# A change to a kernel

A Trainium2 kernel in raw Bass. Each change is traced through the code before it is run; then its result is given, and at the end why.

## The inputs

From the reference program:

~~~python
D_MODEL = 1024
BATCH = 1
SEQ = 256
DEPTH = 1
D_MIX = D_MODEL
D_CONV = D_MIX // 2
CONV_GROUPS = 8
D_GLA = D_MIX - D_CONV
GLA_HEADS = 4
HEAD_V = D_GLA // GLA_HEADS
HEAD_K = HEAD_V // 2
D_GLA_K = GLA_HEADS * HEAD_K
GATE_RANK = 16
GATE_NORMALIZER = 16.0
CHUNK = 64
D_FF = 2816
CONV_WIDTH = 3
EPS = 1e-6
SPLIT_SIZES = (D_CONV, D_CONV, D_CONV,
               D_GLA_K, D_GLA_K, D_GLA, D_GLA,
               GATE_RANK, GATE_RANK)
D_IN = sum(SPLIT_SIZES)
QBLK = 128
P_DIM = 256
MLA_HEADS = 8
Q_LORA = 256
KV_LORA = 128
NOPE_D = 64
ROPE_D = 32
V_D = 64
ROPE_THETA = 10000.0
ML_HEADS = 4
ML_HD = 128
ML_W = ML_HEADS * ML_HD
CONV_K = 4
MIX_W = MLA_HEADS * V_D + ML_W
IN_W = Q_LORA + KV_LORA + ROPE_D + ML_W + ML_W + ML_HEADS + ML_HEADS
N_GROUPS = 4
EXPERTS_PER_GROUP = 8
N_EXPERTS = N_GROUPS * EXPERTS_PER_GROUP
TOP_K = 2
D_EXPERT = 256
MOE_BLK = 128
_drawn_inputs = setup_inputs
def setup_inputs(seed=0):
    out = dict(first_inputs(seed))
    for name, value in second_inputs(seed + 1).items():
        if name != "x":
            out[name + "_2"] = value
    return out
def setup_inputs(seed=0):
    import zlib
    import numpy as np
    out = dict(_drawn_inputs(seed))
    spreads = {}
    factors = {'gate_bias_fwd': 2.871,
     'gate_bias_bwd': 2.804,
     'q_norm_g_2': 8.0,
     'kv_norm_g_2': 7.984,
     'conv_b_2': 3.882,
     'b_igate_2': 64.0,
     'mh_norm_g_2': 13.791,
     'ml_skip_2': 24.863,
     'b_router_group_2': 64.0,
     'b_router_expert_2': 42.057,
     'norm_ple_g_2': 64.0,
     'norm_ffn_g_2': 6.189}
    for name, (base, spread) in spreads.items():
        noise = np.random.default_rng([zlib.crc32(name.encode()), seed]).standard_normal(out[name].shape)
        drawn = base * np.exp(spread * noise) if base else spread * noise
        out[name] = jnp.asarray(drawn.astype(out[name].dtype))
    for name, factor in factors.items():
        out[name] = (out[name] * factor).astype(out[name].dtype)
    return out
~~~

## The kernel

This version passes the check below. Parts that the changes do not touch are left out, as marked.

~~~python
from contextlib import ExitStack
import numpy as np
import concourse.bass as bass
from concourse import mybir
F32 = mybir.dt.float32
F32R = mybir.dt.float32r
BF16 = mybir.dt.bfloat16
I32 = mybir.dt.int32
ALU = mybir.AluOpType
ACT = mybir.ActivationFunctionType
AX = mybir.AxisListType.X
P = 128
SEQ = 256
TB = SEQ // P
D = 1024
KD = D // P
# ... lines 17 to 19 left out
CH = 64
# ... lines 21 to 30 left out
A_SCALE = 1.0 / float(np.sqrt(NOPE + ROPE))
THETA = 10000.0
# ... lines 33 to 42 stand in the diff
def build(nc, a, out):
    with ExitStack() as ctx:
        sems = {}
        STEPS = {
            "pe_mix1": (("lr_done", 1), ("q_done", 1), ("pre_done", 2), ("k_done", 1), ("v_done", 2), ("gc_done", 2),
                        ("gv_done", 2), ("gb_done", 2), ("go_done", 2), ("scores_done", 4), ("kot_done", 2),
# ... lines 49 to 68 left out
        for group, steps in STEPS.items():
            base = 0
# ... lines 71 to 75 left out
        def sig(name):
            name = shared[name][0] if name in shared else name
            if name not in sems:
                sems[name] = ctx.enter_context(nc.semaphore(name))
            return sems[name]
        def sb(name, shape, dt=F32):
            return ctx.enter_context(nc.sbuf_tensor(name, shape, dt))
        ps = ctx.enter_context(nc.psum_tensor("ps", [P, 8, 512], F32))
        x_tok = sb("x_tok", [P, TB, D])
        hn = sb("hn", [P, TB, D])
        hT = sb("hT", [P, KD, SEQ])
        W_at = nc.sbuf_base
        W = sb("W", [P, SLOTS * UNIT])
        junk = sb("junk", [P, D])
        gbc = sb("gbc", [P, D])
        ident = sb("ident", [P, P])
        ones = sb("ones", [P, P])
# ... lines 93 to 95 left out
        prow = sb("prow", [P, P])
        par = sb("par", [P, P])
# ... lines 98 to 104 stand in the diff
            return [nc.alloc_sbuf_tensor_at(f"{name}_{part}", [P, n], F32R, offset=base + 4 * (word + k * n)).ap()
                    for k, part in enumerate(("high", "low"))]
        def slot(n):
            s = (n % SLOTS) * UNIT
            return W[:, s:s + UNIT]
# ... lines 110 to 114 left out
        off = [0]
        def take(n):
            o = off[0]
            off[0] += n
            assert off[0] <= NAR, off
            return arena[:, o:o + n]
        def v3(t, a_):
            return t.rearrange("p (a b) -> p a b", a=a_)
# ... lines 123 to 153 left out
        off[0] = 0
# ... lines 155 to 161 left out
        off[0] = 4224
# ... lines 163 to 167 left out
        brt = take(36)
        bif = take(2)
# ... lines 170 to 176 stand in the diff
        ptok = v3(take(512), 2)
        off[0] += -(arena_at // 4 + off[0]) % 8
        KEEP = off[0]
        w_up_hl = [v4(t, 4, KD) for t in split_pair("w_up", arena_at, KEEP, 4096)]
        uact_hl = [v4(t, 2, 2) for t in split_pair("uact", arena_at, KEEP + 8192, 1024)]
        hT_hl = [v3(t, KD) for t in split_pair("hT", W_at, 0, 2048)]
        w_dn_hl = [v3(t, 2) for t in split_pair("w_down", W_at, UNIT, 2048)]
# ... lines 184 to 201 left out
        off[0] = 0
# ... lines 203 to 215 left out
        mmv = v3(small[:, 18:34], 8)
        mstd = small[:, 34:42]
# ... lines 218 to 245 stand in the diff
        w_in = a["w_in"][0].rearrange("(k p) n -> p k n", p=P)
        w_out = a["w_out"][0].rearrange("(k p) n -> p k n", p=P)
# ... lines 248 to 254 left out
        w_pg = a["w_ple_gate_2"][0].rearrange("(k p) n -> p k n", p=P)
        wA = W[:, 5 * UNIT:6 * UNIT][:, 0:KD * 416].rearrange("p (k n) -> p k n", k=KD)
        PAN = [W[:, s * UNIT:(s + 1) * UNIT].rearrange("p (k n) -> p k n", k=KD) for s in range(SLOTS)]
# ... lines 258 to 270 stand in the diff
        DN = [W[:, 4 * UNIT + s * 2048:4 * UNIT + (s + 1) * 2048].rearrange("p (i n) -> p i n", i=2) for s in (0, 1)]
        KV_AT = (((3, 0), (1, 0), (3, 256)), ((0, 0), (4, 0), (0, 256)))
# ... lines 273 to 276 left out
        def _(sp):
# ... lines 278 to 280 left out
            for n, (src, width) in enumerate(dense):
                if n == 1:
                    sp.wait_ge(sig("frow_landed"), 16)
                if n >= SLOTS:
                    sp.wait_ge(sig("panel_used"), n - SLOTS + 1)
                sp.dma_start(panel(n, width), src).then_inc(sig(f"landed{n % SLOTS}"), 16)
# ... lines 287 to 290 left out
            def load_up(i, s):
                for g in range(2):
                    sp.dma_start(U[s][:, :, g, :],
                                 w_up[:, :, bass.ds(i * 256 + g * D_FF, 256)]).then_inc(sig(f"up_landed{s}"), 16)
            def load_down(i, s):
                sp.dma_start(DN[s], w_down[:, bass.ds(i * 2, 2), :]).then_inc(sig(f"down_landed{s}"), 16)
# ... lines 297 to 323 left out
            sp.dma_start(PAN[0], w_in2[:, :, C2_XM:C2_XM + 512]).then_inc(sig("xm_landed"), 16)
            sp.dma_start(PAN[1], w_in2[:, :, C2_Z:C2_Z + 512]).then_inc(sig("zw_landed"), 16)
# ... lines 326 to 328 left out
            sp.dma_start(wm[:, 1], a["w_mk_2"][0].rearrange("h d e -> d h e")).then_inc(sig("wm_landed"), 16)
            sp.dma_start(wm[:, 2], a["w_mv_2"][0].rearrange("h d e -> d h e")).then_inc(sig("wm_landed"), 16)
# ... lines 331 to 375 stand in the diff
            sp.wait_ge(sig("stored"), 32)
        @block.gpsimd
        def _(pool):
            pool.memset(ident[:], 0.0).then_inc(sig("cleared"), 1)
            pool.memset(ones[:], 1.0).then_inc(sig("cleared"), 1)
# ... lines 381 to 387 left out
            pool.affine_select(out=ident[:], in_=ident[:], compare_op=ALU.not_equal, fill=1.0, base=0,
                               pattern=[[-1, P]], channel_multiplier=1).then_inc(sig("ident_ready"), 1)
            pool.memset(rmask.rearrange("p (c t) -> p c t", t=CH)[:, :, 0:1], 0.0).then_inc(sig("rmask_ready"), 1)
            pool.affine_select(out=mask2[:, 0, :], in_=mask2[:, 0, :], compare_op=ALU.is_ge, fill=0.0, base=0,
                               pattern=[[1, P]], channel_multiplier=-1).then_inc(sig("mask_cut"), 1)
            pool.affine_select(out=mask2[:, 1, :], in_=mask2[:, 1, :], compare_op=ALU.is_ge, fill=0.0, base=0,
                               pattern=[[-1, P]], channel_multiplier=1).then_inc(sig("mask_cut"), 1)
            pool.wait_ge(sig("mask_cut"), 2)
            pool.affine_select(out=mask2[:, :, 0:CH], in_=mask2[:, :, 0:CH], compare_op=ALU.is_ge, fill=0.0,
                               base=CH - 1, pattern=[[0, 2], [0, CH]], channel_multiplier=-1).then_inc(sig("mask_cut"), 1)
            pool.affine_select(out=mask2[:, :, CH:P], in_=mask2[:, :, CH:P], compare_op=ALU.is_ge, fill=0.0,
                               base=-CH, pattern=[[0, 2], [0, CH]], channel_multiplier=1).then_inc(sig("mask_cut"), 1)
# ... lines 400 to 405 left out
            for i in range(ROPE // 2):
                inv = float(np.float32(1.0) / np.float32(np.float32(THETA) ** (np.float32(2 * i) / np.float32(ROPE))))
# ... lines 408 to 414 stand in the diff
                               pattern=[[-1, 4], [0, P]], channel_multiplier=1).then_inc(sig("const2"), 1)
            pool.wait_ge(sig("const2"), 1)
            pool.affine_select(out=cmask[:, 0:P], in_=cmask[:, 0:P], compare_op=ALU.is_ge, fill=NEG, base=0,
                               pattern=[[1, P]], channel_multiplier=-1).then_inc(sig("const2"), 1)
            pool.wait_ge(sig("const2"), 2)
            pool.affine_select(out=ustrict, in_=ustrict, compare_op=ALU.is_gt, fill=0.0, base=0,
                               pattern=[[1, P]], channel_multiplier=-1).then_inc(sig("const2"), 1)
# ... lines 422 to 444 left out
        def _(act):
            def link(ins, count=[0]):
                count[0] += 1
                ins.then_inc(sig("act_chain"), 1)
                act.wait_ge(sig("act_chain"), count[0])
            act.dma_start(prow[0:NROW, :], a["rows"]).then_inc(sig("rows_landed"), 16)
            act.dma_start(frow3, a["conv_ffn"][0].rearrange("t (r c) -> r t c", c=P)).then_inc(sig("frow_landed"), 16)
            act.dma_start(gbc[:], a["norm_mix_post"][0:1, :].broadcast_to([P, D])).then_inc(sig("gbc_landed"), 16)
# ... lines 453 to 474 left out
            act.copy(lr[0:RANK], ps[0:RANK, 2, :].rearrange("p (d t) -> p d t", d=2)).then_inc(sig("lr_ready"), 1)
# ... lines 476 to 570 left out
            for h in range(2):
                act.wait_ge(sig("xm_done"), at("xm_done", h + 1))
                act.copy(xmT[:, 2 * h:2 * h + 2, 3:259], v3(ps[:, 6 + h, :], 2)).then_inc(sig("xm_ready"), 1)
            for h in range(2):
                act.wait_ge(sig("z2_done"), at("z2_done", h + 1))
                act.activation(szT[:, 2 * h:2 * h + 2, :], v3(ps[:, 2 + h, :], 2), ACT.Silu).then_inc(sig("sz_ready"), 1)
            for h in range(M_HEADS):
                act.wait_ge(sig("conv2_done"), at("conv2_done", h + 1))
                act.activation(xcT[:, h, :], xcT[:, h, :], ACT.Silu, bias=par_c("conv_b_2", h)).then_inc(sig("xc_ready"), 1)
            for hp in range(4):
                act.wait_ge(sig("qa_done"), at("qa_done", hp + 1))
                act.copy(qTa[0:64, 2 * hp:2 * hp + 2, :], v3(ps[0:64, 2 * (hp % 2), :], 2)).then_inc(sig("qn_ready"), 1)
            for hp in range(4):
                act.wait_ge(sig("ka_done"), at("ka_done", hp + 1))
                act.copy(kTa[0:64, 2 * hp:2 * hp + 2, :], v3(ps[0:64, 4 + hp, :], 2)).then_inc(sig("kn_ready"), 1)
            for b in range(TB):
                act.wait_ge(sig("v2_done"), at("v2_done", b + 1))
                act.copy(v2[:, b, :], ps[:, b, :]).then_inc(sig("v2_ready"), 1)
            act.wait_ge(sig("ucol_ready"), at("ucol_ready", 1))
            act.activation(ufl, ufl, ACT.Exp, scale=-1.0).then_inc(sig("floor_ready"), 1)
            for h in range(2):
                act.wait_ge(sig("mq_done"), at("mq_done", h + 1))
                act.copy(mqT[:, 2 * h:2 * h + 2, :], v3(ps[:, 6 + h, :], 2)).then_inc(sig("mq_ready"), 1)
            for h in range(2):
                act.wait_ge(sig("mk_done"), at("mk_done", h + 1))
                act.mul(mkT[:, 2 * h:2 * h + 2, :], v3(ps[:, h, :], 2), float(P) ** -0.5).then_inc(sig("mk_ready"), 1)
            for b in range(TB):
                act.wait_ge(sig("mv_done"), at("mv_done", b + 1))
                act.copy(vext[:, b, :, 0:128], v3(ps[:, 3 - b, :], 4)).then_inc(sig("mv_ready"), 1)
# ... lines 600 to 602 left out
            for i in range(2 * 4 + 2):
# ... lines 604 to 611 left out
                if 1 <= i <= 8:
# ... lines 613 to 616 left out
                    act.copy(PTs[(i - 1) % 2][:, 0:n, :], v3(ps[:, 2 + (i - 1) % 2, 0:n * P], n)).then_inc(sig("PTs_ready"), 1)
                if i >= 2 and i % 2 == 1:
                    hp = (i - 2) // 2
                    act.wait_ge(sig("pv_done"), i - 1)
                    act.copy(hT[:, hp, :], ps[:, 4 + hp % 2, 0:256]).then_inc(sig("at_ready"), 1)
            for h in range(M_HEADS):
                act.activation(xcT[:, h, :], xcT[:, h, :], ACT.Copy, scale=par_c("ml_skip_2", h)).then_inc(sig("skip_ready"), 1)
# ... lines 624 to 626 left out
            act.wait_ge(sig("gsub_ready"), at("gsub_ready", 1))
            act.activation(g4[1], g4[1], ACT.Exp).then_inc(sig("rt_exp"), 1)
# ... lines 629 to 660 stand in the diff
                    act.wait_ge(sig("pg_done"), 2 * b + half + 1)
                    act.activation(sgate[:, b, 512 * half:512 * half + 512], ps[:, 4 + 2 * b + half, :],
# ... lines 663 to 665 left out
        def _(dve):
            def link(ins, count=[0]):
                count[0] += 1
                ins.then_inc(sig("dve_chain"), 1)
                dve.wait_ge(sig("dve_chain"), count[0])
# ... lines 671 to 690 left out
            def post_norm(r):
                dve.wait_ge(sig("gbc_landed"), 16 * (r + 1))
                for b in range(TB):
# ... lines 694 to 698 left out
                    dve.tensor_tensor(x_tok[:, b, :], x_tok[:, b, :], hn[:, b, :], ALU.add).then_inc(sig("x_ready"), 1)
            norm(0, "norm_mix_pre")
            for d, name in enumerate(("gate_bias_fwd", "gate_bias_bwd")):
                dve.wait_ge(sig("pre_done"), at("pre_done", d + 1))
                dve.tensor_tensor(v3(zz[:, d, :], 2), v3(ps[:, 4 + d, :], 2),
                                  par_c(name, 0, 2).unsqueeze(2).broadcast_to([P, 2, SEQ]), ALU.add).then_inc(sig("z_ready"), 1)
# ... lines 705 to 719 left out
            dve.sem_inc(sig("rest_ready"), 1)
# ... lines 721 to 732 left out
            for tap in range(3):
                for t in range(4):
                    w = par_c("conv_a", 4 * tap + t)
                    src = mT[:, t, tap:tap + 256]
                    if tap == 0:
                        ins = dve.tensor_scalar(cv[:, t, :], src, w, None, ALU.mult)
                    else:
                        ins = dve.scalar_tensor_tensor(cv[:, t, :], src, w, cv[:, t, :], ALU.mult, ALU.add)
# ... lines 741 to 758 left out
            for k in range(3):
                dve.wait_ge(sig("kv_done"), at("kv_done", 3))
                for d in range(2):
                    bank, o = KV_AT[d][k]
                    kv = v3(ps[:, bank, o:o + 256], 2)
                    if k == 0:
                        ins = dve.tensor_copy(S_st[:, 3 * d], kv)
# ... lines 766 to 909 left out
            for hp in range(4):
                dve.wait_ge(sig("qa_done"), at("qa_done", hp + 1))
                bank = 2 * (hp % 2)
# ... lines 913 to 941 left out
            for i in range(9):
# ... lines 943 to 951 left out
                if i < 8 and i % 2 == 1:
# ... lines 953 to 962 left out
                    dve.tensor_tensor(hmt.rearrange("p b (h e) -> p b h e", h=4)[:, :, h, :], nd[:, :, 0:128],
                                      den.unsqueeze(2).broadcast_to([P, 2, P]), ALU.mult).then_inc(sig("hm_ready"), 1)
# ... lines 965 to 969 left out
            dve.sem_inc(sig("mvar_ready"), 1)
# ... lines 971 to 985 left out
            for b in range(TB):
                dve.wait_ge(sig("y2_done"), at("y2_done", b + 1))
                dve.tensor_tensor(x_tok[:, b, :], x_tok[:, b, :],
                                  ps[:, 4 + 2 * b:6 + 2 * b, :].rearrange("p a b -> p (a b)"), ALU.add).then_inc(sig("x_ready"), 1)
            norm(3, "norm_ffn_g_2")
            dve.memset(RK, -1.0).then_inc(sig("rt_clear"), 1)
            dve.memset(WK, 0.0).then_inc(sig("rt_clear"), 1)
# ... lines 993 to 1018 left out
            first_max(em, sm[2], e32[2], io32, N_EXP)
            dve.tensor_tensor(sm[4], sm[2], sm[1], ALU.subtract).then_inc(sig("msub_ready"), 1)
            dve.wait_ge(sig("rt_exp"), 2)
            link(dve.tensor_reduce(sm[5], g4[1], AX, ALU.add))
            link(dve.scalar_tensor_tensor(sm[5], sm[4], 1.0, sm[5], ALU.add, ALU.mult))
            link(dve.reciprocal(sm[6], sm[5]))
            link(dve.tensor_tensor(sm[7], sm[6], sm[4], ALU.mult))
# ... lines 1026 to 1089 stand in the diff
                                  ps[:, 4 + 2 * b:6 + 2 * b, :].rearrange("p a b -> p (a b)"), ALU.add).then_inc(sig("x_ready"), 1)
            norm(4, "norm_ple_g_2")
            for b in range(TB):
                dve.wait_ge(sig("pw_done"), b + 1)
                for half in range(2):
                    dve.wait_ge(sig("sgate_ready"), 2 * b + half + 1)
# ... lines 1096 to 1105 left out
        def _(pe):
# ... lines 1107 to 1123 left out
            def landed(n):
                pe.wait_ge(sig(f"landed{n % SLOTS}"), 16 * (n // SLOTS + 1))
# ... lines 1126 to 1190 left out
            for k in range(3):
                for d in range(2):
                    c = (k, 3 - k)[d]
                    b, r = c // 2, 64 * (c % 2)
                    bank, o = KV_AT[d][k]
# ... lines 1196 to 1251 left out
            def up(p, q):
# ... lines 1253 to 1260 left out
            def down(p, q):
# ... lines 1262 to 1321 left out
            pe.sem_inc(sig("xm_used"), 1)
# ... lines 1323 to 1330 left out
            pe.sem_inc(sig("zw_used"), 1)
# ... lines 1332 to 1334 left out
            for hp in range(4):
                bank = 2 * (hp % 2)
# ... lines 1337 to 1364 left out
            pe.sem_inc(sig("uq_used"), 1)
# ... lines 1366 to 1395 left out
            pe.sem_inc(sig("wm_used"), 1)
# ... lines 1397 to 1463 left out
            for b in range(TB):
                for half in range(2):
                    pe.wait_ge(sig(f"wo{half}_landed"), 16)
# ... lines 1467 to 1471 left out
            pe.sem_inc(sig("wo_used"), 1)
# ... lines 1473 to 1483 left out
            pe.matmul(ps[:, 3, 0:32], ustrict, e32[3][:, 0, :], start=True, stop=True)
            pe.matmul(ps[:, 3, 32:64], ones[:], e32[3][:, 0, :], start=True, stop=False)
            pe.matmul(ps[:, 3, 32:64], ustrict, e32[3][:, 1, :], start=False, stop=True)
            pe.matmul(ps[:, 3, 64:96], ones[:], e32[3][:, 0, :], start=True, stop=False)
            pe.matmul(ps[:, 3, 64:96], ones[:], e32[3][:, 1, :], start=False, stop=True).then_inc(sig("rank_done"), 1)
            pe.wait_ge(sig("x_ready"), 6)
# ... lines 1490 to 1583 stand in the diff
                        last = pe.matmul(ps[:, 2 * b + half, :], pT[:, k, b * P:(b + 1) * P], wple[:, k, 512 * half:512 * half + 512],
                                         start=(k == 0), stop=(k == 1))
# ... lines 1586 to 1600 stand in the diff
    import concourse.bacc as _bacc
    from concourse import mybir as _mybir
    from concourse.bass_utils import run_bass_kernel_spmd as _run
    nc = _bacc.Bacc("TRN2", target_bir_lowering=False, num_devices=1)
# ... lines 1605 to 1610 stand in the diff
        args[name] = nc.dram_tensor(f"in_{name}_dram", a.shape, _mybir.dt.from_np(a.dtype), kind="ExternalInput").ap()
    out = nc.dram_tensor("out_0_dram", (1, SEQ, D), F32, kind="ExternalOutput").ap()
# ... lines 1613 to 1615 left out
~~~

## The check

Each version is built for the chip and then run in the instruction-level simulator with its race detector on. The run must end, and the outputs must be finite and agree with the reference within bounds. A version can fail by a data race, a semaphore race, a deadlock, NaN or inf, wrong values, a read of memory that it has not written, or a refusal by the build. The simulator fills memory that was never written with NaN and refuses most reads of bytes that still belong to an earlier tile.

## Change 1, to the kernel above

~~~diff
--- before.py
+++ after.py
@@ -33,10 +33,16 @@
 M_HEADS = 4
 C2_KR, C2_XM, C2_Z, C2_I = QL + KVL, QL + KVL + ROPE, QL + KVL + ROPE + 512, QL + KVL + ROPE + 1024
 N_EXP, N_GRP, EPG, F_EXP = 32, 4, 8, 256
-NEP = N_EXP // 2
-CAP = 64
+COLS = 4
+CAP = P // COLS
+NGRP8 = N_EXP // COLS
+MAXR = SEQ // CAP
+UPC, DNC = 4, 2
+CPG = UPC + DNC
+NCHUNK = NGRP8 * CPG
 UNIT = 4096
 SLOTS = 6
+RING = SLOTS + 1
 ROWS = (("norm_mix_pre", 8), ("norm_ffn_pre", 8), ("conv_a", 12), ("gate_bias_fwd", 2), ("gate_bias_bwd", 2),
         ("gla_head_norm", 1), ("norm_mix_g_2", 8), ("q_norm_g_2", 2), ("kv_norm_g_2", 1), ("conv_w_2", 16),
         ("conv_b_2", 4), ("mh_norm_g_2", 4), ("ml_skip_2", 4), ("norm_ffn_g_2", 8), ("norm_ple_g_2", 8))
@@ -98,7 +104,7 @@
         stat = sb("stat", [P, 64])
         small = sb("small", [P, 48])
         cw = sb("cw", [P, 132])[:]
-        NAR = 18688
+        NAR = 19072
         arena_at = nc.sbuf_base
         arena = sb("arena", [P, NAR])
         def split_pair(name, base, word, n):
@@ -170,7 +176,7 @@
         invrow = take(32)
         sgn = take(1)
         icol = take(1)
-        iot = take(64)
+        iot = take(SEQ)
         ustrict = take(P)
         onesr = take(256)
         posi = onesr
@@ -218,28 +224,36 @@
         ang, angr = hmt[:, 0, 0:256], hmt[:, 0, 256:512]
         rtb = [hmt[:, 1, 0:512], hmt[:, 0, 0:512]]
         off[0] = 0
-        OH = [v3(take(256), 2) for _ in range(2)]
-        OHW = [v3(take(256), 2) for _ in range(2)]
-        SC = [take(256) for _ in range(2)]
-        aT = [v3(take(256), 2) for _ in range(2)]
-        sg = [take(256) for _ in range(2)]
-        atok = [take(256) for _ in range(2)]
-        rkp = [take(4) for _ in range(2)]
-        wkp = [take(4) for _ in range(2)]
+        OH = v3(take(256), 2)
+        OHW = v3(take(256), 2)
+        SC = take(256)
+        aT = v3(take(256), 2)
+        sg = take(256)
+        atok = take(256)
         off[0] = KEEP
-        xg = [v3(take(1024), KD) for _ in range(2)]
-        Yp = [v3(take(1024), 2) for _ in range(2)]
-        RK = take(64)
-        WK = take(64)
+        xg = v3(take(1024), KD)
+        Yp = v3(take(1024), 2)
+        RK = v3(take(64), 2)
+        WK = v3(take(64), 2)
         Lg = v3(take(72), 2)
         e32 = [v3(take(64), 2) for _ in range(6)]
         g4 = [v3(take(8), 2) for _ in range(4)]
         sm = [take(2) for _ in range(12)]
-        nrf = take(8)
-        nri = nrf[:, 4:5].bitcast(I32)
+        rcnt = take(8)
+        rgt = take(56)
+        rtab = take(16)
+        rint = take(16).bitcast(I32)
         pT = v3(take(512), 2)
         sgate = v3(take(2048), 2)
-        assert off[0] <= NAR, off
+        XSLOT = NAR - UNIT
+        assert off[0] <= XSLOT, off
+        def ring(n):
+            m = n % RING
+            return W[:, m * UNIT:(m + 1) * UNIT] if m < SLOTS else arena[:, XSLOT:XSLOT + UNIT]
+        def up_chunk(n):
+            return ring(n).rearrange("p (c k n) -> p c k n", c=COLS, k=2)
+        def down_chunk(n):
+            return ring(n).rearrange("p (c n) -> p c n", c=COLS)
         def par_c(name, i, n=1):
             c = col[name] + i
             return par[:, c:c + n]
@@ -258,13 +272,9 @@
         uq = W[:, 2 * UNIT:2 * UNIT + 1536].rearrange("p (k n) -> p k n", k=2)
         ukv = W[:, 2 * UNIT + 1536:2 * UNIT + 2560]
         wm = W[:, 3 * UNIT:3 * UNIT + 1536].rearrange("p (m h e) -> p m h e", m=3, h=M_HEADS)
-        wple = W[:, 2 * UNIT:2 * UNIT + 2048].rearrange("p (k n) -> p k n", k=2)
-        GU = [[W[:, (3 * q + e) * UNIT:(3 * q + e + 1) * UNIT].rearrange("p (k g n) -> p k g n", k=KD, g=2)
-               for e in range(2)] for q in range(2)]
-        DE = [W[:, (3 * q + 2) * UNIT:(3 * q + 3) * UNIT].rearrange("p (e f n) -> p e f n", e=2, f=2) for q in range(2)]
-        w_ge = a["w_gate_e_2"][0].rearrange("e (k p) n -> p e k n", p=P)
-        w_ue = a["w_up_e_2"][0].rearrange("e (k p) n -> p e k n", p=P)
-        w_de = a["w_down_e_2"][0].rearrange("e (f p) n -> p e f n", p=P)
+        w_moe = a["w_moe"]
+        wple = ring(NCHUNK)[:, 0:2048].rearrange("p (k n) -> p k n", k=2)
+        wpg = [ring(NCHUNK + 1 + h).rearrange("p (k n) -> p k n", k=KD) for h in range(2)]
         def panel(n, width=512):
             return slot(n)[:, 0:KD * width].rearrange("p (k n) -> p k n", k=KD)
         U = [W[:, s * UNIT:(s + 1) * UNIT].rearrange("p (k g n) -> p k g n", k=KD, g=2) for s in (2, 3)]
@@ -331,45 +341,28 @@
             sp.dma_start(PAN[4], w_o[:, :, 0:512]).then_inc(sig("wo0_landed"), 16)
             sp.wait_ge(sig("a2_used"), 1)
             sp.dma_start(PAN[5], w_o[:, :, 512:1024]).then_inc(sig("wo1_landed"), 16)
-            def load_gu(expert, q, e):
-                for g, w in ((0, w_ge), (1, w_ue)):
-                    sp.dma_start(GU[q][e][:, :, g, :], w[:, bass.ds(expert, 1), :, :].rearrange("p e k n -> p (e k) n"))\
-                      .then_inc(sig(f"gu{e}_landed{q}"), 16)
-            def load_de(expert, q):
-                sp.dma_start(DE[q], w_de[:, bass.ds(expert, 2), :, :]).then_inc(sig(f"de_landed{q}"), 16)
-            sp.wait_ge(sig("xm_used"), 1)
-            load_gu(0, 0, 0)
-            sp.wait_ge(sig("zw_used"), 1)
-            load_gu(1, 0, 1)
-            sp.wait_ge(sig("uq_used"), 1)
-            load_de(0, 0)
-            sp.wait_ge(sig("wm_used"), 1)
-            load_gu(2, 1, 0)
-            sp.wait_ge(sig("wo_used"), 1)
-            load_gu(3, 1, 1)
-            load_de(2, 1)
+            def load_chunk(n):
+                g, j = divmod(n, CPG)
+                sp.dma_start(ring(n), w_moe[g, j]).then_inc(sig(f"ring{n % RING}_landed"), 16)
+            for n, name in enumerate(("xm_used", "zw_used", "uq_used", "wm_used", "wo_used", "wo_used", "wo_used")):
+                sp.wait_ge(sig(name), 1)
+                load_chunk(n)
             sp.wait_ge(sig("rounds_ready"), 1)
-            rounds = sp.value_load(nri[0:1, :], min_val=1, max_val=SEQ // CAP)
-            def reload_pair(h, t, q):
-                first, second, turn = t * 2, t * 2 + 1, h + 1
-                if not isinstance(t, int):
-                    first, second = sp.snap(first), sp.snap(second)
-                turn = sp.snap(turn)
-                for e in range(2):
-                    sp.wait_ge(sig(f"gu{e}_used{q}"), turn)
-                    load_gu((first, second)[e], q, e)
-                sp.wait_ge(sig(f"de_used{q}"), turn)
-                load_de(first, q)
-            with sp.Fori(0, rounds) as r:
-                with sp.Fori(0, NEP // 2 - 1) as i:
-                    for q in range(2):
-                        reload_pair(r * (NEP // 2) + i, i * 2 + 2 + q, q)
-                for q in range(2):
-                    reload_pair(r * (NEP // 2) + NEP // 2 - 1, q, q)
-            sp.wait_ge(sig("slots_free"), 1)
-            sp.dma_start(wple, a["w_ple_2"][0].rearrange("(k p) n -> p k n", p=P)).then_inc(sig("wple_landed"), 16)
-            sp.dma_start(PAN[3], w_pg[:, :, 0:512]).then_inc(sig("pg0_landed"), 16)
-            sp.dma_start(PAN[4], w_pg[:, :, 512:1024]).then_inc(sig("pg1_landed"), 16)
+            for n in range(RING, NCHUNK + 3):
+                g, j = divmod(n - RING, CPG)
+                if j == 0 or n == RING:
+                    ends = sp.value_load(rint[0:1, 8 + g:9 + g], min_val=1, max_val=NGRP8 * MAXR)
+                if j < UPC:
+                    sp.wait_ge(sig("upw_used"), ends * UPC + (j + 1))
+                else:
+                    sp.wait_ge(sig("downw_used"), ends * DNC + (j - UPC + 1))
+                if n < NCHUNK:
+                    load_chunk(n)
+                elif n == NCHUNK:
+                    sp.dma_start(wple, a["w_ple_2"][0].rearrange("(k p) n -> p k n", p=P)).then_inc(sig(f"ring{n % RING}_landed"), 16)
+                else:
+                    h = n - NCHUNK - 1
+                    sp.dma_start(wpg[h], w_pg[:, :, 512 * h:512 * h + 512]).then_inc(sig(f"ring{n % RING}_landed"), 16)
             for b in range(TB):
                 sp.wait_ge(sig("out_ready"), b + 1)
                 sp.dma_start(out[0, b * P:(b + 1) * P, :], hn[:, b, :]).then_inc(sig("stored"), 16)
@@ -408,7 +401,7 @@
                 pool.memset(invrow[0:1, i:ROPE:ROPE // 2], inv).then_inc(sig("cleared2"), 1)
                 n += 1
                 pool.wait_ge(sig("cleared2"), n)
-            pool.iota(iot, pattern=[[1, 64]], base=0, channel_multiplier=0,
+            pool.iota(iot, pattern=[[1, SEQ]], base=0, channel_multiplier=0,
                       allow_small_or_imprecise_dtypes=True).then_inc(sig("cleared2"), 1)
             pool.wait_ge(sig("cleared2"), n + 1)
             pool.affine_select(out=sel4[0:4], in_=sel4[0:4], compare_op=ALU.not_equal, fill=-1.0, base=0,
@@ -629,32 +622,25 @@
             act.wait_ge(sig("msub_ready"), at("msub_ready", 1))
             act.activation(sm[4], sm[4], ACT.Exp).then_inc(sig("rt_exp"), 1)
             act.wait_ge(sig("rounds_ready"), 1)
-            rounds = act.value_load(nri[0:1, :], min_val=1, max_val=SEQ // CAP)
-            for name in ("sc_ready", "sg_ready", "ypa_ready", "aT_ready"):
-                act.sem_inc(sig(name), 2)
-            def scatter_out(n, q):
-                act.wait_ge(sig("oht_done"), n + 3)
-                act.copy(SC[q], ps[:, 3, 0:256]).then_inc(sig("sc_ready"), 1)
-            def expert_act(n, q):
-                act.wait_ge(sig("u_done"), n + 3)
-                act.activation(sg[q], ps[:, 2, 0:F_EXP], ACT.Silu).then_inc(sig("sg_ready"), 1)
-            def rows_out(n, q):
-                act.wait_ge(sig("d_done"), n + 3)
-                act.copy(Yp[q][:, 0, :], ps[:, 3, :]).then_inc(sig("ypa_ready"), 1)
-            def act_step(n, q, more=True):
-                expert_act(n, q)
-                act.wait_ge(sig("at_done"), n + 3)
-                if more:
-                    scatter_out(n + 1, 1 - q)
-                act.copy(aT[q], v3(ps[:, 3, 256:512], 2)).then_inc(sig("aT_ready"), 1)
-                rows_out(n, q)
-            with act.Fori(0, rounds) as r:
-                scatter_out(r * NEP, 0)
-                act_step(r * NEP, 0)
-                with act.Fori(0, NEP // 2 - 1) as i:
-                    act_step(r * NEP + i * 2 + 1, 1)
-                    act_step(r * NEP + i * 2 + 2, 0)
-                act_step(r * NEP + NEP - 1, 1, more=False)
+            for name in ("sc_ready", "sg_ready", "ypa_ready", "ypb_ready", "aT_ready"):
+                act.sem_inc(sig(name), 1)
+            def act_step(n):
+                act.wait_ge(sig("upw_used"), n * UPC + 2 * UPC)
+                act.activation(sg, ps[:, 2, 0:F_EXP], ACT.Silu).then_inc(sig("sg_ready"), 1)
+                act.wait_ge(sig("oht_done"), n + 2)
+                act.copy(SC, ps[:, 0, 0:256]).then_inc(sig("sc_ready"), 1)
+                act.wait_ge(sig("at_done"), n + 2)
+                act.copy(aT, v3(ps[:, 3, 0:256], 2)).then_inc(sig("aT_ready"), 1)
+                act.wait_ge(sig("downw_used"), n * DNC + 2 * DNC)
+                act.copy(Yp[:, 1, :], ps[:, 2, :]).then_inc(sig("ypb_ready"), 1)
+                act.copy(Yp[:, 0, :], ps[:, 3, :]).then_inc(sig("ypa_ready"), 1)
+            begun = 0
+            for g in range(NGRP8):
+                rounds = act.value_load(rint[0:1, g:g + 1], min_val=1, max_val=MAXR)
+                with act.Fori(0, rounds) as r:
+                    act_step(begun + r)
+                if g + 1 < NGRP8:
+                    begun = act.value_load(rint[0:1, 8 + g:9 + g], min_val=1, max_val=NGRP8 * MAXR)
             norm(4)
             for b in range(TB):
                 for half in range(2):
@@ -1026,64 +1012,49 @@
             dve.tensor_tensor(e32[3], e32[1], e32[2], ALU.add).then_inc(sig("sel_ready"), 1)
             link(dve.tensor_tensor(e32[1], e32[1], wide(sm[6], N_EXP), ALU.mult))
             link(dve.tensor_tensor(e32[2], e32[2], wide(sm[7], N_EXP), ALU.mult))
-            link(dve.tensor_tensor(WK.rearrange("p (e b) -> p b e", b=2), e32[1], e32[2], ALU.add))
+            link(dve.tensor_tensor(WK, e32[1], e32[2], ALU.add))
             dve.wait_ge(sig("rank_done"), at("rank_done", 1))
             dve.wait_ge(sig("sel_ready"), at("sel_ready", 1))
             link(dve.scalar_tensor_tensor(e32[4], v3(ps[:, 3, 0:64], 2), 1.0, e32[3], ALU.add, ALU.mult))
-            link(dve.tensor_scalar(RK.rearrange("p (e b) -> p b e", b=2), e32[4], -1.0, None, ALU.add))
-            link(dve.tensor_reduce(nrf[:, 0:1], ps[:, 3, 64:96], AX, ALU.max))
-            for n in range(SEQ // CAP):
-                link(dve.tensor_scalar(nrf[:, 1 + (n > 0):2 + (n > 0)], nrf[:, 0:1], CAP * n + 0.5, None, ALU.is_gt))
-                if n:
-                    link(dve.tensor_tensor(nrf[:, 1:2], nrf[:, 1:2], nrf[:, 2:3], ALU.add))
-            dve.tensor_copy(nri, nrf[:, 1:2]).then_inc(sig("rounds_ready"), 1)
+            link(dve.tensor_scalar(RK, e32[4], -1.0, None, ALU.add))
+            link(dve.tensor_reduce(rcnt, ps[:, 3, 64:96].rearrange("p (g c) -> p g c", c=COLS), AX, ALU.max))
+            marks = iot.rearrange("p (m t) -> p m t", t=CAP)[:, 1:MAXR, 0]
+            link(dve.tensor_tensor(v3(rgt, 8), rcnt.unsqueeze(2).broadcast_to([P, NGRP8, MAXR - 1]),
+                                   marks.unsqueeze(1).broadcast_to([P, NGRP8, MAXR - 1]), ALU.is_gt))
+            link(dve.tensor_reduce(rtab[:, 0:8], v3(rgt, 8), AX, ALU.add))
+            link(dve.tensor_scalar(rtab[:, 0:8], rtab[:, 0:8], 1.0, None, ALU.add))
+            link(dve.tensor_tensor_scan(rtab[:, 8:16], ones[:, 0:8], rtab[:, 0:8], 0.0, ALU.mult, ALU.add))
+            dve.tensor_copy(rint, rtab).then_inc(sig("rounds_ready"), 1)
+            dve.memset(Yp, 0.0).then_inc(sig("step_clear"), 1)
+            dve.memset(SC, 0.0).then_inc(sig("step_clear"), 1)
             dve.wait_ge(sig("rounds_ready"), 1)
-            rounds = dve.value_load(nri[0:1, :], min_val=1, max_val=SEQ // CAP)
-            for name in ("oh_ready", "xg_ready", "a_ready", "ypb_ready"):
-                dve.sem_inc(sig(name), 2)
-            dve.sem_inc(sig("cols_ready"), 2)
-            def one_hot(n, t, q):
-                dve.wait_ge(sig("g_done"), n + 1)
-                dve.tensor_copy(rkp[q], RK[:, bass.ds(t * 4, 4)]).then_inc(sig("rk_ready"), 1)
-                dve.tensor_copy(wkp[q], WK[:, bass.ds(t * 4, 4)]).then_inc(sig("cols_ready"), 1)
-                dve.wait_ge(sig("rk_ready"), n + 1)
-                dve.wait_ge(sig("cols_ready"), n + 3)
-                for e in range(2):
-                    for b in range(TB):
-                        r_, w_ = (v[q][:, 2 * e + b:2 * e + b + 1] for v in (rkp, wkp))
-                        o = slice(CAP * e, CAP * e + CAP)
-                        dve.tensor_scalar(OH[q][:, b, o], iot, r_, None, ALU.is_equal).then_inc(sig("oh_part"), 1)
-                        ins = dve.tensor_scalar(OHW[q][:, b, o], iot, r_, w_, ALU.is_equal, ALU.mult)
-                        ins.then_inc(sig("oh_ready") if (e, b) == (1, 1) else sig("oh_part"), 1)
-            def gathered(n, q):
-                dve.wait_ge(sig("g_done"), n + 3)
-                for h in range(2):
-                    ins = dve.tensor_tensor(xg[q][:, 4 * h:4 * h + 4, :], v3(ps[:, h, :], 4),
-                                            par_c("norm_ffn_g_2", 4 * h, 4).unsqueeze(2).broadcast_to([P, 4, P]), ALU.mult)
-                    ins.then_inc(sig("xg_ready") if h else sig("xg_half"), 1)
-            def gate_up(n, q):
-                dve.wait_ge(sig("sg_ready"), n + 3)
-                dve.tensor_tensor(atok[q], sg[q], ps[:, 2, F_EXP:2 * F_EXP], ALU.mult).then_inc(sig("a_ready"), 1)
-            def rows_out(n, q):
-                dve.wait_ge(sig("d_done"), n + 3)
-                dve.tensor_copy(Yp[q][:, 1, :], ps[:, 2, :]).then_inc(sig("ypb_ready"), 1)
-            def dve_step(n, t, q, more=True):
-                if more:
-                    one_hot(n + 1, t + 1, 1 - q)
-                gate_up(n, q)
-                if more:
-                    gathered(n + 1, 1 - q)
-                rows_out(n, q)
-            with dve.Fori(0, rounds) as r:
-                one_hot(r * NEP, 0, 0)
-                gathered(r * NEP, 0)
-                dve_step(r * NEP, 0, 0)
-                with dve.Fori(0, NEP // 2 - 1) as i:
-                    dve_step(r * NEP + i * 2 + 1, i * 2 + 1, 1)
-                    dve_step(r * NEP + i * 2 + 2, i * 2 + 2, 0)
-                dve_step(r * NEP + NEP - 1, NEP - 1, 1, more=False)
-                dve.tensor_scalar(RK, RK, -float(CAP), None, ALU.add).then_inc(sig("rk_down"), 1)
-                dve.wait_ge(sig("rk_down"), r + 1)
+            for name in ("oh_ready", "ohw_ready", "xga_ready", "xgb_ready", "a_ready"):
+                dve.sem_inc(sig(name), 1)
+            def dve_step(n, g, r):
+                e0 = COLS * g
+                rank = RK[:, :, e0:e0 + COLS].unsqueeze(3).broadcast_to([P, 2, COLS, CAP])
+                wt = WK[:, :, e0:e0 + COLS].unsqueeze(3).broadcast_to([P, 2, COLS, CAP])
+                slots = iot[:, bass.ds(r * CAP, CAP)].unsqueeze(1).unsqueeze(1).broadcast_to([P, 2, COLS, CAP])
+                oh4, ohw4 = (t.rearrange("p b (c s) -> p b c s", c=COLS) for t in (OH, OHW))
+                dve.wait_ge(sig("gxb_done"), n + 1)
+                dve.tensor_tensor(oh4, slots, rank, ALU.is_equal).then_inc(sig("oh_ready"), 1)
+                dve.wait_ge(sig("oh_ready"), n + 2)
+                dve.wait_ge(sig("oht_done"), n + 1)
+                dve.tensor_tensor(ohw4, oh4, wt, ALU.mult).then_inc(sig("ohw_ready"), 1)
+                for h, name in ((0, "a"), (1, "b")):
+                    dve.wait_ge(sig(f"gx{name}_done"), n + 2)
+                    dve.tensor_tensor(xg[:, 4 * h:4 * h + 4, :], v3(ps[:, h, :], 4),
+                                      par_c("norm_ffn_g_2", 4 * h, 4).unsqueeze(2).broadcast_to([P, 4, P]),
+                                      ALU.mult).then_inc(sig(f"xg{name}_ready"), 1)
+                dve.wait_ge(sig("sg_ready"), n + 2)
+                dve.tensor_tensor(atok, sg, ps[:, 2, F_EXP:2 * F_EXP], ALU.mult).then_inc(sig("a_ready"), 1)
+            begun = 0
+            for g in range(NGRP8):
+                rounds = dve.value_load(rint[0:1, g:g + 1], min_val=1, max_val=MAXR)
+                with dve.Fori(0, rounds) as r:
+                    dve_step(begun + r, g, r)
+                if g + 1 < NGRP8:
+                    begun = dve.value_load(rint[0:1, 8 + g:9 + g], min_val=1, max_val=NGRP8 * MAXR)
             dve.wait_ge(sig("moe_done"), 1)
             for b in range(TB):
                 dve.tensor_tensor(x_tok[:, b, :], x_tok[:, b, :],
@@ -1490,94 +1461,80 @@
             for n in range(4):
                 pe.matmul(ps[:, 4 + n, :], zb[:, 0:P], zb[:], start=True, stop=False, skip_group_check=True)
             pe.wait_ge(sig("rounds_ready"), 1)
-            rounds = pe.value_load(nri[0:1, :], min_val=1, max_val=SEQ // CAP)
-            for name in ("oht_done", "g_done", "u_done", "at_done", "d_done", "scatter_done"):
-                pe.sem_inc(sig(name), 2)
-            def turn(n, q):
-                pe.wait_ge(sig("oh_ready"), n + 3)
+            pe.wait_ge(sig("step_clear"), 2)
+            for name, n in (("gxa_done", 1), ("gxb_done", 1), ("oht_done", 1), ("at_done", 1), ("upw_used", UPC), ("downw_used", DNC)):
+                pe.sem_inc(sig(name), n)
+            def landed_chunk(n):
+                pe.wait_ge(sig(f"ring{n % RING}_landed"), 16 * (n // RING + 1))
+            def gather(n):
+                pe.wait_ge(sig("oh_ready"), n + 2)
+                pe.wait_ge(sig("sc_ready"), n + 1)
+                for h, name in ((0, "a"), (1, "b")):
+                    pe.wait_ge(sig(f"xg{name}_ready"), n + 1)
+                    for k in range(4 * h, 4 * h + 4):
+                        for b in range(TB):
+                            last = pe.matmul(ps[:, h, (k % 4) * P:(k % 4 + 1) * P], hn[:, b, k * P:(k + 1) * P], OH[:, b, :],
+                                             start=(b == 0), stop=(b == 1))
+                    last.then_inc(sig(f"gx{name}_done"), 1)
+            def expert_up(n, g):
+                pe.wait_ge(sig("ypb_ready"), n + 1)
+                for j in range(UPC):
+                    landed_chunk(CPG * g + j)
+                    if j % 2 == 0:
+                        pe.wait_ge(sig("xga_ready" if j == 0 else "xgb_ready"), n + 2)
+                    for kk in range(2):
+                        k = 2 * j + kk
+                        for c in range(COLS):
+                            last = pe.matmul(ps[CAP * c:CAP * c + CAP, 2, :], xg[:, k, CAP * c:CAP * c + CAP],
+                                             up_chunk(CPG * g + j)[:, c, kk, :], start=(k == 0), stop=(k == KD - 1))
+                    last.then_inc(sig("upw_used"), 1)
+            def scatter(n):
                 pe.wait_ge(sig("ypa_ready"), n + 1)
-                for b in range(TB):
-                    last = pe.transpose(ps[:, 3, b * P:(b + 1) * P], OHW[q][:, b, :], ident[:])
-                last.then_inc(sig("oht_done"), 1)
-            def turn_act(n, q):
-                pe.wait_ge(sig("a_ready"), n + 3)
-                for f in range(2):
-                    last = pe.transpose(ps[:, 3, 256 + f * P:256 + (f + 1) * P], atok[q][:, f * P:(f + 1) * P], ident[:])
-                last.then_inc(sig("at_done"), 1)
-            def gather(n, q):
-                pe.wait_ge(sig("xg_ready"), n + 2)
-                for k in range(KD):
-                    for b in range(TB):
-                        last = pe.matmul(ps[:, k // 4, (k % 4) * P:(k % 4 + 1) * P], hn[:, b, k * P:(k + 1) * P], OH[q][:, b, :],
-                                         start=(b == 0), stop=(b == 1))
-                last.then_inc(sig("g_done"), 1)
-            def expert_up(n, h, q):
-                pe.wait_ge(sig("xg_ready"), n + 3)
-                pe.wait_ge(sig("ypb_ready"), n + 2)
-                for e in range(2):
-                    pe.wait_ge(sig(f"gu{e}_landed{q}"), h * 32 + 32)
-                for k in range(KD):
-                    for e in range(2):
-                        last = pe.matmul(ps[CAP * e:CAP * e + CAP, 2, :], xg[q][:, k, CAP * e:CAP * e + CAP],
-                                         GU[q][e][:, k, :, :], start=(k == 0), stop=(k == KD - 1))
-                last.then_inc(sig("u_done"), 1)
-                pe.wait_ge(sig("u_done"), n + 3)
-                pe.sem_inc(sig(f"gu0_used{q}"), 1)
-                pe.sem_inc(sig(f"gu1_used{q}"), 1)
-            def scatter(n, q):
-                pe.wait_ge(sig("ypa_ready"), n + 3)
-                pe.wait_ge(sig("ypb_ready"), n + 3)
+                pe.wait_ge(sig("ypb_ready"), n + 1)
                 for b in range(TB):
                     for half in range(2):
-                        last = pe.matmul(ps[:, 4 + 2 * b + half, :], SC[q][:, b * P:(b + 1) * P], Yp[q][:, half, :],
+                        last = pe.matmul(ps[:, 4 + 2 * b + half, :], SC[:, b * P:(b + 1) * P], Yp[:, half, :],
                                          start=False, stop=True, skip_group_check=True)
                 last.then_inc(sig("scatter_done"), 1)
-            def expert_down(n, h, q):
-                pe.wait_ge(sig("aT_ready"), n + 3)
-                pe.wait_ge(sig(f"de_landed{q}"), h * 16 + 16)
-                for half, bank in ((0, 3), (1, 2)):
-                    for f in range(2):
-                        for e in range(2):
-                            last = pe.matmul(ps[CAP * e:CAP * e + CAP, bank, :], aT[q][:, f, CAP * e:CAP * e + CAP],
-                                             DE[q][:, e, f, 512 * half:512 * half + 512], start=(f == 0), stop=(f == 1))
-                last.then_inc(sig("d_done"), 1)
-                pe.wait_ge(sig("d_done"), n + 3)
-                pe.sem_inc(sig(f"de_used{q}"), 1)
-            def pe_step(n, h, q):
-                expert_up(n, h, q)
-                scatter(n - 1, 1 - q)
-                turn(n + 1, 1 - q)
-                turn_act(n, q)
-                gather(n + 1, 1 - q)
-                expert_down(n, h, q)
-            with pe.Fori(0, rounds) as r:
-                n0, h0 = r * NEP, r * (NEP // 2)
-                turn(n0, 0)
-                gather(n0, 0)
-                expert_up(n0, h0, 0)
-                pe.wait_ge(sig("sc_ready"), n0 + 3)
-                turn(n0 + 1, 1)
-                turn_act(n0, 0)
-                gather(n0 + 1, 1)
-                expert_down(n0, h0, 0)
-                with pe.Fori(0, NEP // 2 - 1) as i:
-                    pe_step(n0 + i * 2 + 1, h0 + i, 1)
-                    pe_step(n0 + i * 2 + 2, h0 + i + 1, 0)
-                expert_up(n0 + NEP - 1, h0 + NEP // 2 - 1, 1)
-                scatter(n0 + NEP - 2, 0)
-                turn_act(n0 + NEP - 1, 1)
-                expert_down(n0 + NEP - 1, h0 + NEP // 2 - 1, 1)
-                scatter(n0 + NEP - 1, 1)
-            pe.wait_ge(sig("scatter_done"), rounds * NEP + 2)
+            def turn(n):
+                pe.wait_ge(sig("ohw_ready"), n + 2)
+                for b in range(TB):
+                    last = pe.transpose(ps[:, 0, b * P:(b + 1) * P], OHW[:, b, :], ident[:])
+                last.then_inc(sig("oht_done"), 1)
+            def turn_act(n):
+                pe.wait_ge(sig("a_ready"), n + 2)
+                for f in range(2):
+                    last = pe.transpose(ps[:, 3, f * P:(f + 1) * P], atok[:, f * P:(f + 1) * P], ident[:])
+                last.then_inc(sig("at_done"), 1)
+            def expert_down(n, g):
+                pe.wait_ge(sig("aT_ready"), n + 2)
+                for f in range(DNC):
+                    landed_chunk(CPG * g + UPC + f)
+                    for half, bank in ((1, 2), (0, 3)):
+                        for c in range(COLS):
+                            last = pe.matmul(ps[CAP * c:CAP * c + CAP, bank, :], aT[:, f, CAP * c:CAP * c + CAP],
+                                             down_chunk(CPG * g + UPC + f)[:, c, 512 * half:512 * half + 512],
+                                             start=(f == 0), stop=(f == 1))
+                    last.then_inc(sig("downw_used"), 1)
+            def pe_step(n, g):
+                gather(n)
+                expert_up(n, g)
+                scatter(n)
+                turn(n)
+                turn_act(n)
+                expert_down(n, g)
+            begun = 0
+            for g in range(NGRP8):
+                rounds = pe.value_load(rint[0:1, g:g + 1], min_val=1, max_val=MAXR)
+                with pe.Fori(0, rounds) as r:
+                    pe_step(begun + r, g)
+                begun = pe.value_load(rint[0:1, 8 + g:9 + g], min_val=1, max_val=NGRP8 * MAXR)
+            scatter(begun)
+            pe.wait_ge(sig("scatter_done"), begun + 1)
             pe.sem_inc(sig("moe_done"), 1)
-            for q in range(2):
-                for e in range(2):
-                    pe.wait_ge(sig(f"gu{e}_landed{q}"), rounds * (NEP * 16) + 32)
-                pe.wait_ge(sig(f"de_landed{q}"), rounds * (NEP * 8) + 16)
-            pe.sem_inc(sig("slots_free"), 1)
             norm(4)
             pe.wait_ge(sig("pT_ready"), at("pT_ready", 1))
-            pe.wait_ge(sig("wple_landed"), 16)
+            landed_chunk(NCHUNK)
             for b in range(TB):
                 for half in range(2):
                     for k in range(2):
@@ -1586,15 +1543,15 @@
                 last.then_inc(sig("pw_done"), 1)
             for b in range(TB):
                 for half in range(2):
-                    pe.wait_ge(sig(f"pg{half}_landed"), 16)
+                    landed_chunk(NCHUNK + 1 + half)
                     for k in range(KD):
-                        last = pe.matmul(ps[:, 4 + 2 * b + half, :], hT[:, k, b * P:(b + 1) * P], PAN[3 + half][:, k, :],
+                        last = pe.matmul(ps[:, 4 + 2 * b + half, :], hT[:, k, b * P:(b + 1) * P], wpg[half][:, k, :],
                                          start=(k == 0), stop=(k == KD - 1))
                     last.then_inc(sig("pg_done"), 1)
 _INS = ["x", "norm_mix_post", "norm_ffn_post", "w_in", "gate_up_fwd", "gate_up_bwd", "w_out", "w_up",
         "conv_ffn", "w_down", "p_2", "positions_2", "w_in_2", "w_uq_2", "w_ukv_2", "w_mq_2", "w_mk_2", "w_mv_2",
         "b_igate_2", "b_fgate_2", "w_o_2", "w_router_group_2", "b_router_group_2", "w_router_expert_2",
-        "b_router_expert_2", "w_gate_e_2", "w_up_e_2", "w_down_e_2", "w_ple_2", "w_ple_gate_2",
+        "b_router_expert_2", "w_ple_2", "w_ple_gate_2",
         "final_norm_g_2"]
 def kernel(**inputs):
     import numpy as _np
@@ -1605,6 +1562,10 @@
     arrays, args = {}, {}
     laid_out = {name: inputs[name] for name in _INS}
     laid_out["rows"] = _np.concatenate([_np.asarray(inputs[name]).reshape(-1, P) for name, _ in ROWS])
+    up = _np.concatenate([_np.asarray(inputs[name])[0] for name in ("w_gate_e_2", "w_up_e_2")], axis=2)
+    up = up.reshape(NGRP8, COLS, UPC, 2, P, 2 * F_EXP).transpose(0, 2, 4, 1, 3, 5).reshape(NGRP8, UPC, P, UNIT)
+    down = _np.asarray(inputs["w_down_e_2"])[0].reshape(NGRP8, COLS, DNC, P, D).transpose(0, 2, 3, 1, 4).reshape(NGRP8, DNC, P, UNIT)
+    laid_out["w_moe"] = _np.concatenate([up, down], axis=1)
     for name, value in laid_out.items():
         a = _np.ascontiguousarray(value)
         arrays[f"in_{name}_dram"] = a
~~~

### Trace

1. The hunks in order.
- Constants: COLS 4, CAP 32, NGRP8 8, MAXR 8, UPC 4, DNC 2, CPG 6, NCHUNK 48, RING 7.
- NAR 18688 to 19072; `iot` 64 to 256 words.
- MoE buffers single-buffered; RK/WK become [P,2,32]; new `rcnt`, `rgt`, `rtab`, `rint`; slot 6 sits in the arena at XSLOT.
- Views `w_moe`, `wple`, `wpg`.
- SP: ring loads with `ring*_landed`, `upw_used`, `downw_used`.
- Pool: wider iota.
- ACT: one step, banks 2, 0, 3, 2, 3.
- DVE: round table, clears, one-hots, xg, atok.
- PE: gather, up, scatter, turn, turn_act, down; banks 0-3 and 4-7.
- Host: `w_moe` packing.

2. Arena. From KEEP the takes are 1024+1024+64+64+72+384+32+24+8+56+16+16+512+2048 = 5344 words. XSLOT = 19072-4096 = 14976, so KEEP must be at most 9632. The old `uact` pair ended at KEEP+10240 inside 18688, so the old KEEP was at most 8448; `iot` adds 192, plus alignment. The assert holds, and the uact pair still fits 19072.

3. SBUF total in words: x_tok, hn, hT 6144; W 24576; junk, gbc 2048; ident, ones, prow, par 512; stat, small, cw 244; arena 19072. The sum is 52596 words, or 210384 bytes. The Trainium skill (SBUF page) gives about 208 KiB usable, leaving about 2,400 bytes for the tensors of lines 93-95, which are left out. The growth is 1536 bytes. Whether the rest fits cannot be formed; it stays a risk.

4. Does slot 6 overwrite something live? `load_chunk(6)` waits for `wo_used`, after the second output projection. Everything taken for MoE and the final stage lies below XSLOT, and brt, iot, ustrict and ptok lie below KEEP. Attention buffers that may reach 14976 and above are left out; they should feed the projection that `wo_used` follows. No printed line makes a late read there.

5. Rounds table. `marks` is iot at 32, 64, ..., 224, seven values; rgt is 8x7 = 56. A count of 32 gives 1 round, 33 gives 2, 256 gives 8. The scan computes 1*state + rounds, an inclusive sum, in rtab[8:16]. Each link waits for its producer. Does DVE see iot and ones? DVE waits `rank_done`; the matmuls up to that one read ustrict, whose final select the pool issues after waiting on the iota, and read ones too. The order is inherited from there if PE waits for ustrict in its hidden lines, as it must before reading it. SP, ACT, DVE and PE load rint after `rounds_ready`, and nothing rewrites it.

6. SP counts. Take group 0 with 2 rounds: ends = 2. upw_used starts at 4; step 0 reaches 8; chunk 0 of step 1 gives 9. SP's n=7 waits 2*4+1 = 9. Chunk 4: downw starts at 2, step 0 gives 4, step 1's first gives 5; SP waits 2*2+1 = 5. Middle, n=27: 20 = (3,2), waits ends*4+3, matching the third up chunk of the last round. Last, n=50: 43 = (7,1). For n=48, 41 = (6,5), ends was loaded at n=43 for g=6. Reuse is always after the last round's matmuls complete, since the increments ride on the matmul.

7. Landed counts. Chunk 48 uses ring 6, loaded at 6, 13, ..., 48: seven loads, 112 = 16*(6+1). Chunk 49 uses ring 0: eight loads, 128. Are two DMAs ever in flight on one of these semaphores? The next load needs the old chunk's use, which needed its full landing. No mixing. A group needs six chunks and the ring has seven, so the group's repeats cannot starve.

8. One-hot. Operands have free dims 2, 4, 32: three, which the 3-D tensor_tensor pattern holds. The last slice starts at 7*32 = 224 and ends at 256, inside iot. OH(n) waits `gxb_done` n+1, initial 1 plus n gathers, so gather(n-1) is finished. OHW waits `oh_ready` n+2 for the read after write and `oht_done` n+1 for turn(n-1). The ranks no longer need decrementing, since iot supplies absolute slots; unselected entries are -1 and match nothing.

9. Banks 0 and 1. gather(n) waits `sc_ready` n+1, so ACT has emptied the previous transposes from bank 0; xga/xgb at n+1 cover DVE's last reads. DVE then reads bank 0 while PE fills bank 1: different banks. turn(n) rewrites bank 0 only after expert_up waited `xga_ready` n+2.

10. Bank 2. expert_up waits `ypb_ready` n+1. ACT reads gate after upw_used 4n+8 (n=0: 4+4 = 8). DVE reads the up half after `sg_ready`, so ACT and DVE do not meet there. turn_act waits `a_ready` n+2 and expert_down waits `aT_ready` n+2 before PE writes bank 2 again. ACT next reads it after downw_used 2n+4.

11. Bank 3. turn_act follows scatter(n), which waited `ypa_ready` n+1, so ACT's old copy is done. The n=0 case: DVE's rank reads were linked before `rounds_ready`. expert_down waits on ACT's aT copy.

12. Accumulation. Four column groups interleave in bank 2 or 3, each at its own 32-partition quadrant. By the Trainium skill (PSUM page), a first-matmul flag clears bank x written quadrants only, so k=0 of c=1 leaves c=0 alone. Output starts 0, 32, 64, 96 are the legal column tiles. In down, f=0 starts each (bank, c) and f=1 adds. Gather pairs finish one region before the next starts.

13. SBUF reuse. xg(n) is written after `gxa_done` n+2; that matmul follows expert_up(n-1), and the TensorE page states matmuls complete in program order. SC(n) follows turn(n), itself after scatter(n). Yp(n) follows down(n). sg(n+1) needs upw of n+1, which needs xgb(n+1), behind atok(n) on strict-FIFO DVE. atok(n) likewise follows turn_act(n-1).

14. scatter(0) reads SC and Yp before ACT writes them. DVE's two memsets raise `step_clear` to 2 and PE waits for 2; zeros are added. The final scatter(N) waits ypa and ypb N+1, and sc precedes them on ACT. Scatters 0..N give N+1 increments; PE waits `begun + 1`, with the former initial 2 removed. Consistent.

15. Deadlock? PE gather(n) needs oh(n), which needs gather(n-1); ohw(n) needs turn(n-1); ACT's SC(n) needs turn(n), which needs ohw(n), issued before xg(n). Every edge points backwards. The first trip closes through the initial increments of 1, each given by one engine before its first counted instruction.

16. Host. up reshapes to [g,c,j,kk,P,512] and transposes to [g,j,P,c,kk,n], 4*2*512 = 4096, matching `(c k n)`, gate first as Silu reads it. down becomes [g,f,P,c,D], 4096. Bank 2 is half 1 into Yp[:,1], bank 3 half 0 into Yp[:,0]: correct. PE finishes reading slots 6, 0 and 1 before wple and wpg land there.

17. No fault stands. The riskiest new access is the DMA into arena slot 6, closed by `wo_used` and `assert off[0] <= XSLOT`; next is the unseen remainder of SBUF. The forecast is a pass, with space or a hidden arena overlap as the remaining doubt.

Verdict before the run: it passes the check (chance of passing: 84 in 100).

### Result

The version passed the check. It also gave the right result on a Trainium2 chip.

## Why change 1 passed

A near version failed with a data race:

~~~text
PsumBankConflict: PSUM bank conflict (core 0): DVE READ(ps) and the earlier PE WRITE(ps) both use PSUM bank 1, partitions 0-31, and nothing orders them: the earlier instruction is PE instruction #2062 and engine DVE is only synchronized with PE instructions through #2054.
Prior Instruction I-4116 :  PE Matmult out=[dt.float32@ps_set+896:[[4096, 128], [1, 128]]] in=[dt.float32@arena_set+128:[[19072, 128], [1, 128]], dt.float32@hn_set+1920:[[2048, 128], [1, 128]]] start_tensor_calc=False stop_tensor_calc=True tile_size=(128, 128) tile_position=(0, 0)  update:S[pe_mix1]++1
[cut]
~~~

From that version to this one (the hunks that bear on the fault; 4 others are left out):

~~~diff
--- before.py
+++ after.py
@@ -1037,5 +1037,5 @@
                 slots = iot[:, bass.ds(r * CAP, CAP)].unsqueeze(1).unsqueeze(1).broadcast_to([P, 2, COLS, CAP])
                 oh4, ohw4 = (t.rearrange("p b (c s) -> p b c s", c=COLS) for t in (OH, OHW))
-                dve.wait_ge(sig("gb_done"), n + 1)
+                dve.wait_ge(sig("gxb_done"), n + 1)
                 dve.tensor_tensor(oh4, slots, rank, ALU.is_equal).then_inc(sig("oh_ready"), 1)
                 dve.wait_ge(sig("oh_ready"), n + 2)
@@ -1043,5 +1043,5 @@
                 dve.tensor_tensor(ohw4, oh4, wt, ALU.mult).then_inc(sig("ohw_ready"), 1)
                 for h, name in ((0, "a"), (1, "b")):
-                    dve.wait_ge(sig(f"g{name}_done"), n + 2)
+                    dve.wait_ge(sig(f"gx{name}_done"), n + 2)
                     dve.tensor_tensor(xg[:, 4 * h:4 * h + 4, :], v3(ps[:, h, :], 4),
                                       par_c("norm_ffn_g_2", 4 * h, 4).unsqueeze(2).broadcast_to([P, 4, P]),
@@ -1463,5 +1463,5 @@
             pe.wait_ge(sig("rounds_ready"), 1)
             pe.wait_ge(sig("step_clear"), 2)
-            for name, n in (("ga_done", 1), ("gb_done", 1), ("oht_done", 1), ("at_done", 1), ("upw_used", UPC), ("downw_used", DNC)):
+            for name, n in (("gxa_done", 1), ("gxb_done", 1), ("oht_done", 1), ("at_done", 1), ("upw_used", UPC), ("downw_used", DNC)):
                 pe.sem_inc(sig(name), n)
             def landed_chunk(n):
@@ -1475,5 +1476,5 @@
                             last = pe.matmul(ps[:, h, (k % 4) * P:(k % 4 + 1) * P], hn[:, b, k * P:(k + 1) * P], OH[:, b, :],
                                              start=(b == 0), stop=(b == 1))
-                    last.then_inc(sig(f"g{name}_done"), 1)
+                    last.then_inc(sig(f"gx{name}_done"), 1)
             def expert_up(n, g):
                 pe.wait_ge(sig("ypb_ready"), n + 1)
~~~

The riskiest point is DVE's read of bank 1 in `v3(ps[:, h, :], 4)`. It is right only if `dve.wait_ge(sig(f"gx{name}_done"), n + 2)` counts this gather and nothing else.

`sig` first maps a name through `shared`, and `STEPS` already lists `("gb_done", 2)` under `"pe_mix1"`. The near version reused `gb_done`. The message shows the result: the gather's last matmul carries `update:S[pe_mix1]++1`. That shared counter already stands high from earlier work, so a wait for `n + 2` passes at once.

The operands identify the matmul. `ps_set+896` is bank 1 from column 384, and `hn_set+1920` is b=1, k=7. Each half has 2*4 = 8 matmuls, so #2062 ends half 1 and #2054 ends half 0. DVE being synchronized through #2054 fits a `ga_done` wait that worked and a `gb_done` wait that did not.

The names `gxa_done` and `gxb_done` start from their own `pe.sem_inc` of 1, and the waits then order the read after the matmul. The deciding rule is the code's name mapping, confirmed by the message. The PSUM page separately makes two engines in one bank and quadrant at once a hardware error. The near version on a chip: not run.

The trace in hindsight. The forecast was right. The main support is steps 8, 9 and 14, whose counts hold on recount. The gap is that steps 8 and 9 relied on `gxb_done` and `gxa_done` without testing the names against `STEPS`, where `gb_done` is printed; that is the risk the near version met. Step 13 protects sg by "behind atok(n) on strict-FIFO DVE"; the stronger closure is `a_ready`, which turn_act waits for before PE goes on to expert_up(n+1). Steps 3, 4 and 5 rested partly on left-out lines; the pass settles the space doubt, and the pass and the right chip result show no harmful overlap with slot 6 on the tested inputs.

To carry over. When new semaphore names pass through a helper that maps names onto shared counters, search the printed table for each name before trusting a wait that assumes the count starts at zero.
